# Retention state update for the decode samples: outer-product matmul over the full partition height, with the unused rows of both operands cleared

A Trainium2 kernel in raw Bass, reviewed for correctness before it was run.

## The reference

~~~python
import math
import jax, jax.numpy as jnp
from jax import lax
import numpy as np
D_MODEL = 1024
BATCH = 1
SEQ = 512
DEPTH = 2
DEC_BATCH = 8
DEC_SEQ = 1
PAST_LEN = 512
PAGE_SIZE = 128
N_SB_LAYERS = (DEPTH + 1) // 2
N_RET_LAYERS = DEPTH // 2
SB_HEADS = 8
SB_HEAD_DIM = 64
SB_WIDTH = SB_HEADS * SB_HEAD_DIM
QBLOCK = 128
SB_BIAS_INIT = -6.0
POOL_WINDOWS = (2, 4, 8, 16)
POOL_GROUP = 128
POOL_WIDTH = len(POOL_WINDOWS) * POOL_GROUP
POOL_BUF = max(POOL_WINDOWS) - 1
EVEN_IN = 3 * SB_WIDTH + POOL_WIDTH
EVEN_MIX = SB_WIDTH + POOL_WIDTH
RET_HEADS = 4
RET_QK_DIM = 256
RET_V_DIM = 512
RET_QK_WIDTH = RET_HEADS * RET_QK_DIM
RET_V_WIDTH = RET_HEADS * RET_V_DIM
ODD_IN = 2 * RET_QK_WIDTH + 2 * RET_V_WIDTH
RET_CHUNK = 128
ROPE_BASE = 10000.0
D_FF = 2816
N_SUB = 3
NORM_EPS = 1e-6
kernel_name = 'hybrid_stickbreak_pool_retention_step'
def rmsnorm(x, g):
    xf = x.astype(jnp.float32)
    y = xf * lax.rsqrt(jnp.mean(xf * xf, axis=-1, keepdims=True) + NORM_EPS)
    return (y * g.astype(jnp.float32)).astype(x.dtype)
def adaln_pre(x, m, g):
    return rmsnorm(x, g) * (1 + m[:, 1][:, None]) + m[:, 0][:, None]
def adaln_post(x, y, m, g, res_w):
    return x + res_w * m[:, 2][:, None] * rmsnorm(y, g)
def swiglu(h, w_in, w_out):
    gt, up = jnp.split(h @ w_in, 2, axis=-1)
    return (jax.nn.silu(gt) * up) @ w_out
def rotary(x, pos):
    half = x.shape[-1] // 2
    inv = ROPE_BASE ** (-jnp.arange(half, dtype=jnp.float32) / half)
    ang = pos[:, None] * inv[None, :]
    cos = jnp.cos(ang)[None, :, None, :]
    sin = jnp.sin(ang)[None, :, None, :]
    xf = x.astype(jnp.float32)
    x1, x2 = xf[..., :half], xf[..., half:]
    return jnp.concatenate([x1 * cos - x2 * sin, x1 * sin + x2 * cos], axis=-1).astype(x.dtype)
def stick_breaking(q, k, v, q_pos0, sb_bias):
    T = q.shape[1]
    scale = SB_HEAD_DIM ** -0.5
    bias = sb_bias.astype(jnp.float32)[None, :, None, None]
    outs = []
    for qs in range(0, T, QBLOCK):
        qe = min(qs + QBLOCK, T)
        kend = max(q_pos0 + qe - 1, 1)
        qb, kb, vb = q[:, qs:qe], k[:, :kend], v[:, :kend]
        q_pos = q_pos0 + jnp.arange(qs, qe)
        k_pos = jnp.arange(kend)
        mask = k_pos[None, :] < q_pos[:, None]
        z = jnp.einsum('bqhd,bkhd->bhqk', qb, kb).astype(jnp.float32) * scale + bias
        log_1m = jnp.where(mask, jax.nn.log_sigmoid(-z), 0.0)
        log_w = jax.nn.log_sigmoid(z) + lax.cumsum(log_1m, axis=3, reverse=True) - log_1m
        w = jnp.where(mask, jnp.exp(log_w), 0.0)
        outs.append(jnp.einsum('bhqk,bkhd->bqhd', w.astype(vb.dtype), vb))
    return jnp.concatenate(outs, axis=1)
def multiscale_pool(u_ext, n_new, pool_w, pool_scale):
    B, PT, C = u_ext.shape
    n_prev = PT - n_new
    cs = jnp.concatenate([jnp.zeros((B, 1, C), jnp.float32),
                          jnp.cumsum(u_ext.astype(jnp.float32), axis=1)], axis=1)
    end = n_prev + 1 + jnp.arange(n_new)
    cs_end = cs[:, end]
    means = []
    for gi, w in enumerate(POOL_WINDOWS):
        start = jnp.maximum(end - w, 0)
        cnt = (end - start).astype(jnp.float32)[None, :, None]
        lo, hi = gi * POOL_GROUP, (gi + 1) * POOL_GROUP
        means.append((cs_end[..., lo:hi] - cs[:, start, lo:hi]) / cnt)
    mean = jnp.concatenate(means, axis=-1)
    d = (mean - u_ext[:, n_prev:].astype(jnp.float32)).astype(u_ext.dtype)
    d = d.reshape(B, n_new, len(POOL_WINDOWS), POOL_GROUP)
    y = jnp.einsum('btgc,gcd->btgd', d, pool_w).reshape(B, n_new, POOL_WIDTH)
    return y * pool_scale
def even_mixer(h, w_in, sb_bias, pool_w, pool_scale, w_out, k_past, v_past, pool_buf):
    B, T, _ = h.shape
    q, k, v, u = jnp.split(h @ w_in, [SB_WIDTH, 2 * SB_WIDTH, 3 * SB_WIDTH], axis=-1)
    q = q.reshape(B, T, SB_HEADS, SB_HEAD_DIM)
    k = k.reshape(B, T, SB_HEADS, SB_HEAD_DIM)
    v = v.reshape(B, T, SB_HEADS, SB_HEAD_DIM)
    if k_past is None:
        k_all, v_all, u_ext, pos0 = k, v, u, 0
    else:
        k_all = jnp.concatenate([k_past.astype(k.dtype), k], axis=1)
        v_all = jnp.concatenate([v_past.astype(v.dtype), v], axis=1)
        u_ext = jnp.concatenate([pool_buf.astype(u.dtype), u], axis=1)
        pos0 = k_past.shape[1]
    o_sb = stick_breaking(q, k_all, v_all, pos0, sb_bias).reshape(B, T, SB_WIDTH)
    o_pool = multiscale_pool(u_ext, T, pool_w, pool_scale)
    y = jnp.concatenate([o_sb, o_pool], axis=-1) @ w_out
    return y, k, v, u_ext[:, -POOL_BUF:]
def retention_chunk(S, q, k, v, log_gamma):
    L = q.shape[1]
    i = jnp.arange(L, dtype=jnp.float32)
    diff = i[:, None] - i[None, :]
    decay = jnp.where(diff[None] >= 0,
                      jnp.exp(jnp.maximum(diff, 0.0)[None] * log_gamma[:, None, None]), 0.0)
    scores = jnp.einsum('blhd,bmhd->bhlm', q, k) * decay[None]
    intra = jnp.einsum('bhlm,bmhe->blhe', scores, v)
    cross = jnp.einsum('blhd,bhde->blhe', q, S) * jnp.exp((i[:, None] + 1.0) * log_gamma[None, :])[None, :, :, None]
    k_dec = k * jnp.exp((L - 1.0 - i)[:, None] * log_gamma[None, :])[None, :, :, None]
    S_new = jnp.exp(L * log_gamma)[None, :, None, None] * S + jnp.einsum('blhd,blhe->bhde', k_dec, v)
    return S_new, intra + cross
def retention_mixer(h, w_in, w_out, S0, pos0):
    B, T, _ = h.shape
    q, k, v, g = jnp.split(h @ w_in, [RET_QK_WIDTH, 2 * RET_QK_WIDTH, 2 * RET_QK_WIDTH + RET_V_WIDTH], axis=-1)
    pos = pos0 + jnp.arange(T, dtype=jnp.float32)
    q = rotary(q.reshape(B, T, RET_HEADS, RET_QK_DIM), pos).astype(jnp.float32)
    k = rotary(k.reshape(B, T, RET_HEADS, RET_QK_DIM), pos).astype(jnp.float32) * (RET_QK_DIM ** -0.5)
    v = v.reshape(B, T, RET_HEADS, RET_V_DIM).astype(jnp.float32)
    log_gamma = jnp.log(1.0 - jnp.exp2(-5.0 - jnp.arange(RET_HEADS, dtype=jnp.float32)))
    if S0 is None:
        S0 = jnp.zeros((B, RET_HEADS, RET_QK_DIM, RET_V_DIM), jnp.float32)
    else:
        S0 = S0.astype(jnp.float32)
    if T % RET_CHUNK == 0:
        nc = T // RET_CHUNK
        xs = tuple(jnp.moveaxis(a.reshape(B, nc, RET_CHUNK, a.shape[2], a.shape[3]), 1, 0) for a in (q, k, v))
        S, o = lax.scan(lambda s, inp: retention_chunk(s, inp[0], inp[1], inp[2], log_gamma), S0, xs)
        o = jnp.moveaxis(o, 0, 1).reshape(B, T, RET_HEADS, RET_V_DIM)
    else:
        S, o = retention_chunk(S0, q, k, v, log_gamma)
    mu = jnp.mean(o, axis=-1, keepdims=True)
    var = jnp.mean(jnp.square(o - mu), axis=-1, keepdims=True)
    o = ((o - mu) * lax.rsqrt(var + 1e-5)).reshape(B, T, RET_V_WIDTH).astype(h.dtype)
    return (o * jax.nn.silu(g)) @ w_out, S
def run_trunk(x, c, sb_past, pool_past, ret_past, pos0, params):
    (w_ada, b_ada, norm_pre, norm_post, ffn_w_in, ffn_w_out,
     w_in_even, sb_bias, pool_w, pool_scale, w_out_even, w_in_odd, w_out_odd) = params
    B = x.shape[0]
    cond = jax.nn.silu(c)
    new_k, new_v, new_pool, new_ret = [], [], [], []
    for l in range(DEPTH):
        mod = (cond @ w_ada[l] + b_ada[l]).reshape(B, N_SUB, 3, D_MODEL)
        h = adaln_pre(x, mod[:, 0], norm_pre[l, 0])
        x = adaln_post(x, swiglu(h, ffn_w_in[l, 0], ffn_w_out[l, 0]), mod[:, 0], norm_post[l, 0], 0.5)
        h = adaln_pre(x, mod[:, 1], norm_pre[l, 1])
        li = l // 2
        if l % 2 == 0:
            kp = None if sb_past is None else sb_past[li][0]
            vp = None if sb_past is None else sb_past[li][1]
            pb = None if pool_past is None else pool_past[li]
            y, k_new, v_new, buf = even_mixer(h, w_in_even[li], sb_bias[li], pool_w[li], pool_scale[li],
                                              w_out_even[li], kp, vp, pb)
            new_k.append(k_new)
            new_v.append(v_new)
            new_pool.append(buf)
        else:
            s0 = None if ret_past is None else ret_past[li]
            y, S = retention_mixer(h, w_in_odd[li], w_out_odd[li], s0, pos0)
            new_ret.append(S)
        x = adaln_post(x, y, mod[:, 1], norm_post[l, 1], 1.0)
        h = adaln_pre(x, mod[:, 2], norm_pre[l, 2])
        x = adaln_post(x, swiglu(h, ffn_w_in[l, 1], ffn_w_out[l, 1]), mod[:, 2], norm_post[l, 2], 0.5)
    return x, new_k, new_v, new_pool, new_ret
def setup_inputs(seed: int = 0) -> dict:
    key = jax.random.key(seed)
    ks = jax.random.split(key, 22)
    f32 = jnp.float32
    n_pages = PAST_LEN // PAGE_SIZE
    n_used = DEC_BATCH * n_pages
    n_phys = n_used + max(1, n_used // 4)
    nrm = lambda k, shape, s: jax.random.normal(k, shape, f32) * s
    page_table = jax.random.permutation(ks[8], n_phys)[:n_used].reshape(DEC_BATCH, n_pages).astype(jnp.int32)
    return {
        'x_prompt': nrm(ks[0], (BATCH, SEQ, D_MODEL), 1.0),
        'x_sample': nrm(ks[1], (DEC_BATCH, DEC_SEQ, D_MODEL), 1.0),
        'c_prompt': nrm(ks[2], (BATCH, D_MODEL), 1.0),
        'c_sample': nrm(ks[3], (DEC_BATCH, D_MODEL), 1.0),
        'cache_k': nrm(ks[4], (N_SB_LAYERS, n_phys, PAGE_SIZE, SB_HEADS, SB_HEAD_DIM), 1.0),
        'cache_v': nrm(ks[5], (N_SB_LAYERS, n_phys, PAGE_SIZE, SB_HEADS, SB_HEAD_DIM), 1.0),
        'state_pool': nrm(ks[6], (N_SB_LAYERS, DEC_BATCH, POOL_BUF, POOL_WIDTH), 1.0),
        'state_ret': nrm(ks[7], (N_RET_LAYERS, DEC_BATCH, RET_HEADS, RET_QK_DIM, RET_V_DIM), 0.5),
        'page_table': page_table,
        'w_ada': nrm(ks[9], (DEPTH, D_MODEL, N_SUB * 3 * D_MODEL), 0.5 * D_MODEL ** -0.5),
        'b_ada': nrm(ks[10], (DEPTH, N_SUB * 3 * D_MODEL), 0.01),
        'norm_pre': 1.0 + nrm(ks[11], (DEPTH, N_SUB, D_MODEL), 0.05),
        'norm_post': 1.0 + nrm(ks[12], (DEPTH, N_SUB, D_MODEL), 0.05),
        'ffn_w_in': nrm(ks[13], (DEPTH, 2, D_MODEL, 2 * D_FF), D_MODEL ** -0.5),
        'ffn_w_out': nrm(ks[14], (DEPTH, 2, D_FF, D_MODEL), D_FF ** -0.5),
        'w_in_even': nrm(ks[15], (N_SB_LAYERS, D_MODEL, EVEN_IN), D_MODEL ** -0.5),
        'sb_bias': SB_BIAS_INIT + nrm(ks[21], (N_SB_LAYERS, SB_HEADS), 0.1),
        'pool_w': nrm(ks[16], (N_SB_LAYERS, len(POOL_WINDOWS), POOL_GROUP, POOL_GROUP), POOL_GROUP ** -0.5),
        'pool_scale': 1.0 + nrm(ks[17], (N_SB_LAYERS, POOL_WIDTH), 0.1),
        'w_out_even': nrm(ks[18], (N_SB_LAYERS, EVEN_MIX, D_MODEL), EVEN_MIX ** -0.5),
        'w_in_odd': nrm(ks[19], (N_RET_LAYERS, D_MODEL, ODD_IN), D_MODEL ** -0.5),
        'w_out_odd': nrm(ks[20], (N_RET_LAYERS, RET_V_WIDTH, D_MODEL), RET_V_WIDTH ** -0.5),
    }
def reference(x_prompt, x_sample, c_prompt, c_sample, cache_k, cache_v, state_pool, state_ret,
              page_table, w_ada, b_ada, norm_pre, norm_post, ffn_w_in, ffn_w_out,
              w_in_even, sb_bias, pool_w, pool_scale, w_out_even, w_in_odd, w_out_odd):
    params = (w_ada, b_ada, norm_pre, norm_post, ffn_w_in, ffn_w_out,
              w_in_even, sb_bias, pool_w, pool_scale, w_out_even, w_in_odd, w_out_odd)
    db, n_pages = page_table.shape
    past_len = n_pages * cache_k.shape[2]
    y_prompt, kp, vp, pp, rp = run_trunk(x_prompt, c_prompt, None, None, None, 0, params)
    sb_past = []
    for li in range(N_SB_LAYERS):
        kg = cache_k[li][page_table].reshape(db, past_len, SB_HEADS, SB_HEAD_DIM)
        vg = cache_v[li][page_table].reshape(db, past_len, SB_HEADS, SB_HEAD_DIM)
        sb_past.append((kg, vg))
    pool_past = [state_pool[li] for li in range(N_SB_LAYERS)]
    ret_past = [state_ret[li] for li in range(N_RET_LAYERS)]
    y_sample, ks_, vs_, ps_, rs_ = run_trunk(x_sample, c_sample, sb_past, pool_past, ret_past, past_len, params)
    return (y_prompt, y_sample,
            jnp.stack(kp, 0), jnp.stack(vp, 0), jnp.stack(pp, 0), jnp.stack(rp, 0),
            jnp.stack(ks_, 0), jnp.stack(vs_, 0), jnp.stack(ps_, 0), jnp.stack(rs_, 0))
_drawn_inputs = setup_inputs
def setup_inputs(seed=0):
    import zlib
    import numpy as np
    out = dict(_drawn_inputs(seed))
    spreads = {}
    factors = {'sb_bias': 8.0}
    for name, (base, spread) in spreads.items():
        noise = np.random.default_rng([zlib.crc32(name.encode()), seed]).standard_normal(out[name].shape)
        drawn = base * np.exp(spread * noise) if base else spread * noise
        out[name] = __import__('jax').numpy.asarray(drawn.astype(out[name].dtype))
    for name, factor in factors.items():
        out[name] = (out[name] * factor).astype(out[name].dtype)
    return out
~~~

## The kernel before

This version passed the check below.

Parts that the change does not touch are left out, as marked.

~~~python
from contextlib import ExitStack
import concourse.bass as bass
from concourse import mybir
F32 = mybir.dt.float32
F32R = mybir.dt.float32r
I32 = mybir.dt.int32
ACT = mybir.ActivationFunctionType
ALU = mybir.AluOpType
AX = mybir.AxisListType
P = 128
DM = 1024
SEQ = 512
NS = 8
KC = DM // P
HP = SEQ // 2
HS = NS // 2
HT = HP + HS
FF = 2816
FC = FF // P
NB = 1 + NS
HEADS = 8
HD = 64
PAST = 512
PAGES = PAST // P
PHYS = 40
WINDOWS = (2, 4, 8, 16)
BUF = 15
RH = 4
RV = 512
VT = RV // P
EPS = 1e-6
ROOT_SET = "natural_log_exp_and_others"
LOG_SET = "natural_log"
EXP_SET = "exp_and_others"
SILU_SET = "silu_and_others"
W8 = 8 * P
W11 = 11 * P
PLAN = [("in0", 2 * FC, W8), ("out0", 16, W11), ("evin", 16, W8), ("evout", 8, W8),
        ("in1", 2 * FC, W8), ("out1", 16, W11), ("in2", 2 * FC, W8), ("out2", 16, W11),
        ("odin", 48, W8), ("odout", 16, W8), ("in3", 2 * FC, W8), ("out3", 16, W11)]
ROWS = {name: n for name, n, _ in PLAN}
WIDTH = {name: w for name, _, w in PLAN}
CHUNKS = 2 * 9 * KC
CGS = 32
INPUTS = ["in0", "evin", "in1", "in2", "odin", "in3"]
OUTPUTS = ["out0", "evout", "out1", "out2", "odout", "out3"]
PARTS = {"out0": 2, "evout": 1, "out1": 2, "out2": 2, "odout": 2, "out3": 2}
SUB = {name: b for b, name in enumerate(OUTPUTS)}
FIRST, SECOND, BOTH = slice(0, 1), slice(1, 2), slice(0, 2)
AHEAD = {"in0": 6, "evin": 12, "in1": 14, "in2": 14, "odin": 12, "in3": 14}
SHARED = {"out0": 2, "evout": 0, "out1": 2, "out2": 2, "odout": 2, "out3": 2}
# ... lines 52 to 58 left out
STEPS = {name: stage_steps(name) for name in ROWS}
# ... lines 60 to 63 left out
TOTAL = _p
STAGE_OF = [name for name in ROWS for _ in STEPS[name]]
FOLLOWS = {"evout": len(STEPS["evin"])}
# ... lines 67 to 82 left out
WEIGHT_FREE = [last_user(p, weight_at) for p in range(TOTAL)]
RAW_FREE = [last_user(p, raw_at) for p in range(TOTAL)]
RAW_COUNT = [16 * sum(raw_slot(q) == raw_slot(p) for q in range(p + 1)) for p in range(TOTAL)]
# ... lines 86 to 95 left out
SPAN = 10
PIECES = ("sum", "refine_y", "scale0", "add0", "square0", "scale1", "add1", "square1", "sum0", "sum1", "root",
          "refine_x", "norm0", "norm1", "shift0", "shift1", "split0", "split1")
TIGHT = dict(zip(PIECES, (0, 1, 1, 2, 2, 3, 4, 4, 3, 5, 5, 6, 6, 7, 6, 7, 8, 9)))
TAIL = dict(zip(PIECES, (0, 1, 1, 2, 2, 2, 3, 3, 4, 5, 5, 6, 6, 7, 7, 8, 9, 10)))
ROWS12 = dict(zip(PIECES, (0, 1, 1, 2, 2, 3, 4, 4, 4, 6, 6, 7, 7, 8, 8, 9, 10, 11)))
ROWS14 = dict(zip(PIECES, (0, 1, 2, 3, 3, 4, 5, 5, 5, 7, 7, 8, 9, 10, 10, 11, 12, 13)))
SLOTS = {(0, 0): TIGHT, (0, 1): TIGHT, (1, 0): TAIL, (1, 1): ROWS12, (2, 0): TIGHT, (2, 1): ROWS14, (3, 0): TAIL,
# ... lines 104 to 110 left out
CG = 32
GROUPS = CHUNKS // KC
# ... lines 113 to 145 left out
ADA, ADA_LOADS = ada_plan()
UNITS = []
# ... lines 148 to 152 left out
OD_FULL = 2 * AHEAD["odin"]
NBUF = 8
PHASE = 16
# ... lines 156 to 173 left out
BANK_JOB = bank_jobs()
BANK_RANK = {job: n for n, (_, job) in enumerate(sorted(BANK_JOB.items()))}
# ... lines 176 to 181 left out
STATE_PLACE = {n: u for u in range(PHASE * RH) for n in states_at(u)}
CROSS_AT = {}
# ... lines 184 to 188 left out
def decoder_step(nc, x_t, c_t, k_pages, v_pages, pool_past, ret_past, table, w_ada, b_ada, g_pre, g_post,
                 w_in, w_out, w_even, w_evout, w_odd, w_odout, bias_b, pool_w, pool_s, rope_c, rope_s, decay,
                 gammas, pool_r, rows, y_t, k_t, v_t, v_s, pool_p, pool_n, ret_p, ret_n):
    with ExitStack() as ctx:
        def sem(name):
            return ctx.enter_context(nc.semaphore(name))
# ... lines 195 to 206 left out
        X = sb("X", [KC, 2, HT])
        HH = sb("HH", [KC, 2, HT], F32R)
        low_at = top[0]
        HL = sb("HL", [KC, 2, HT], F32R)
        Y = at("Y", [KC, 2, HT], low_at)
        hi_at = low_at - size([KC, 2, HT])
        G_at = top[0]
        GH = sb("GH", [FC, 2, HT], F32R)
        GL = sb("GL", [FC, 2, HT], F32R)
        G_end = top[0]
        AFIRST = at("AFIRST", [16, W8], G_at)
        raw_base = top[0]
        RAW = sb("RAW", [3 * W8])
        WH = sb("WH", [3 * W8], F32R)
        WL = sb("WL", [3 * W8], F32R)
        ADS = sb("ADS", [2 * P])
        aw_at = top[0]
        AW = sb("AW", [2, W8])
        MOD = sb("MOD", [CHUNKS, NB])
        CS = at("CS", [KC, NB], G_at + size([16, W8]))
        CSP = sb("CSP", [KC, CG])
        SA1 = sb("SA1", [CHUNKS])
        SA2 = sb("SA2", [CHUNKS])
        ONES = sb("ONES", [P])
        acc_at = top[0]
        ACC = sb("ACC", [2, HT])
        QBM = at("QBM", [392], acc_at)
        HSE = at("HSE", [KC, 2 * NS], acc_at + size([392]), F32R)
        sq_at = top[0]
        SQ = sb("SQ", [2, 2, HT])
        sg_at = top[0]
        SG = sb("SG", [2, 2, HT])
        var_at = top[0]
        VAR = sb("VAR", [2, HT])
        RS = sb("RS", [2, HT])
        ns_at = top[0]
        NT = sb("NT", [2, HT])
        IDENT = sb("IDENT", [P])
        SR = at("SR", [2, RV], raw_base + size([2 * W8]))
        assert top[0] <= nc.sbuf_usable_end, (top[0], nc.sbuf_usable_end)
        GAIN = at("GAIN", [96], ns_at)
        G32 = SQ
        g = G_at
        OHA = at("OHA", [4, 2, HT], g, F32R)
        OLA = at("OLA", [4, 2, HT], g + size([4, 2, HT]), F32R)
        PAGE2 = at("PAGE2", [2, PAGES, 4 * P], g)
        ZR = at("ZR", [SEQ], g)
        ZN = at("ZN", [2, SEQ], g + size([SEQ]))
        u_at = g + size([8, 2, HT])
        UA = at("UA", [4, 16 + SEQ], u_at)
        UB = at("UB", [4, 16 + SEQ], u_at + size([4, 16 + SEQ]))
        chunk, row = size([2, HT]), size([16 + SEQ])
        OHB = [at(f"OHB{n}", [2, HT], u_at + o, F32R) for n, o in enumerate((3 * row, row, 0, 5 * row))]
        OLB = [at(f"OLB{n}", [2, HT], u_at + o, F32R) for n, o in enumerate((3 * row + chunk, 6 * row, 2 * row, 7 * row))]
        g = u_at + 8 * row
        QP = at("QP", [4, SEQ], g); g += size([4, SEQ])
        KP = at("KP", [4, SEQ], g); g += size([4, SEQ])
        VP = at("VP", [4, SEQ], g); g += size([4, SEQ])
        KV = at("KV", [2, PAGES, 4 * P], g); g += size([2, PAGES, 4 * P])
        QKVS = at("QKVS", [8, NS], g); g += size([8, NS])
        BIAS = at("BIAS", [16], g); g += 64
        TRI = at("TRI", [P], g); g += size([P])
        UP = at("UP", [4, 16 + SEQ], g); g += size([4, 16 + SEQ])
        US = at("US", [4, NS, 16], g); g += size([4, NS, 16])
        PWT = at("PWT", [4, P], g); g += size([4, P])
        RCP = at("RCP", [4, 16], g); g += size([4, 16])
        UD = at("UD", [4, NS], g); g += size([4, NS])
        OS = at("OS", [4, NS], g); g += size([4, NS])
        PSC = at("PSC", [4], g); g += 64
        PT = at("PT", [NS * PAGES], g, I32); g += size([32])
        assert g <= G_end, (g, G_end)
        LEN = [SEQ - P * j for j in range(4)]
        OFF = [sum(LEN[:j]) for j in range(4)]
        CAUSAL = sum(LEN)
        ZW = at("ZW", [SEQ], hi_at)
        VSR = at("VSR", [RV], hi_at + size([SEQ]))
        OSM = at("OSM", [RV], hi_at + size([SEQ]) + size([RV]))
        ZS = [at("ZA", [CAUSAL], sq_at)[:], at("ZB", [CAUSAL], low_at)[:]]
        SP = [at("SA", [CAUSAL], var_at)[:], at("SB", [CAUSAL], low_at + size([CAUSAL]))[:],
              at("SC3", [CAUSAL], low_at + 2 * size([CAUSAL]))[:]]
        PAGE = [KV[:, 0], KV[:, 1], PAGE2[:, 0], PAGE2[:, 1]]
        g = G_at
        O32 = at("O32", [16, 2, HT], g)
        OGL = at("OGL", [16, 2, HT], g, F32R); g += size([16, 2, HT])
        SGT = at("SGT", [4, 2, HT], g)
        QR = at("QR", [2, SEQ], g); g += size([2, SEQ])
        KR = at("KR", [2, SEQ], g); g += size([2, SEQ])
        QRS = at("QRS", [2, NS], g); g += size([2, NS])
        KRS = at("KRS", [2, NS], g); g += size([2, NS])
        OGHB = at("OGHB", [8, 2, HT], g, F32R)
        VR = at("VR", [4, RV], g); g += size([4, RV])
        KT = at("KT", [4, 2 * P], g); g += size([4, 2 * P])
        SC = at("SC", [CAUSAL], g); g += size([CAUSAL])
        OGHA = at("OGHA", [4, 2, HT], g, F32R)
        DEC = at("DEC", [SEQ], g); g += size([SEQ])
        COS = at("COS", [2, HT], g); g += size([2, HT])
        SIN = at("SIN", [2, HT], g); g += size([2, HT])
        TR = at("TR", [3, 2, HT], g); g += size([3, 2, HT])
        QM = at("QM", [2, NS * (CGS + 1)], g); g += (size([2, NS * (CGS + 1)]) + 63) // 64 * 64
        KDEC = at("KDEC", [RH, 4], g); g += 64
        RP = at("RP", [2, RV], g); g += size([2, RV])
        VX = at("VX", [RV], g, F32R); g += size([RV])
        VH = at("VH", [RV], ns_at, F32R)
        KX = at("KX", [2 * P], g, F32R); g += size([2 * P])
        KH = at("KH", [2 * P], g, F32R); g += size([2 * P])
        KMB = at("KMB", [4, 2 * P], g, F32R); g += size([4, 2 * P])
        KRR = at("KRR", [2, 2 * CGS], g); g += size([2, 2 * CGS])
        XO = at("XO", [RV], g); g += size([RV])
        HSR = at("HSR", [KC, 2 * CGS], g, F32R); g += size([KC, 2 * CGS])
        ROWT = at("ROWT", [12], g); g += 64
        XS = at("XS", [16], g); g += 64
        VM = at("VM", [2, 4], g); g += 64
        assert g <= G_end, (g, G_end)
        SR2 = at("SR2", [2, RV], sg_at)
        AS = at("AS", [4, RV], aw_at)
        STATE = [SR[:, 0, :], SR[:, 1, :], SR2[:, 0, :], SR2[:, 1, :]] + [AS[:, i, :] for i in range(4)]
        HHC, HLC = [HH[:, k] for k in range(KC)], [HL[:, k] for k in range(KC)]
        GHC, GLC = [GH[:, k] for k in range(FC)], [GL[:, k] for k in range(FC)]
        OHC = [OHA[:, k] for k in range(4)] + [t[:] for t in OHB]
        OLC = [OLA[:, k] for k in range(4)] + [t[:] for t in OLB]
        OGHC = [OGHA[:, c] for c in range(4)] + [OGHB[:, c] for c in range(8)] + [HH[:, e] for e in range(4)]
        OGLC = [OGL[:, c] for c in range(16)]
# ... lines 329 to 332 left out
        PS = [ctx.enter_context(nc.psum_tensor(f"PS{i}", [P, 2, 512], F32)) for i in range(4)]
        ST = PS[2]
        ADAP = PS[3]
# ... lines 336 to 370 left out
        EV = STEPS["evin"]
        EV_FULL = 2 * AHEAD["evin"]
# ... lines 373 to 666 left out
        def even_dve(dve, split_lo, ada_evac, clear_acc, add_y, boundary):
            TREE = ((UP, UA), (UA, UB), (UB, UA), (UA, UB))
# ... lines 669 to 838 left out
                ada_evac("evout", q)
                if hs == SECOND:
                    boundary(2, 0, q - 8)
            for k in range(8, SPAN):
                boundary(2, 0, k)
        def even_pool(pool):
            def mask(h, ready, done):
                pool.wait_ge(ready, h + 1)
                for j in range(4):
                    m = SP[h % 3][:, OFF[j]:OFF[j] + P]
                    last = nc.gpsimd.affine_select(out=m, in_=m, pattern=[[1, P]], compare_op=ALU.is_gt, fill=0.0,
                                                   base=0, channel_multiplier=-1)
                last.then_inc(done, 1)
            def pages(src, b, n):
                for p in range(PAGES):
                    at_ = b * PAGES + p
                    row = pool.value_load(PT[0:1, at_:at_ + 1], min_val=0, max_val=PHYS - 1)
                    pool.dma_start(PAGE[n][:, p, :], src[bass.ds(row, 1)].rearrange(
                        "o p n -> (o p) n")).then_inc(kv_in[n], 16)
            pool.wait_ge(unit_done, POS["evin"])
            nc.gpsimd.memset(TRI[:], 1.0).then_inc(ident_ok, 1)
            pool.wait_ge(ident_ok, 2)
            nc.gpsimd.affine_select(out=TRI[:], in_=TRI[:], pattern=[[-1, P]], compare_op=ALU.is_ge, fill=0.0,
                                    base=0, channel_multiplier=1).then_inc(ident_ok, 1)
            pool.wait_ge(ev_in, 96)
            for q in range(4):
                if q >= 2:
                    pool.wait_ge(kv_used, q - 1)
                for n in range(2):
                    pages(k_pages, 2 * q + n, 2 * (q % 2) + n)
            pool.wait_ge(kv_used, 3)
            for n in range(2):
                pages(v_pages, n, n)
            mask(0, sp_done, sp_ok)
            mask(1, sp_done, sp_ok)
            mask(0, w_done, w_ok)
            for h in range(HEADS):
                if h + 2 < HEADS:
                    mask(h + 2, sp_done, sp_ok)
                if h + 1 < HEADS:
                    mask(h + 1, w_done, w_ok)
                if h % 2 == 0 and h < 6:
                    pool.wait_ge(kv_used, 4 + h // 2 + 1)
                    for n in range(2):
                        pages(v_pages, h + 2 + n, n)
        od_in = sem("od_in"); dec_in = sem("dec_in")
        rot = sem("rot"); turn_half = sem("turn_half"); rot_step = sem("rot_step")
        krr_ready = sem("krr_ready"); hsr_ok = sem("hsr_ok"); qm_zero = sem("qm_zero"); qm_ready = sem("qm_ready")
        v_done = sem("v_done"); v_evac = sem("v_evac"); g_evac = sem("g_evac")
        bank_done = sem("bank_done"); bank_free = sem("bank_free")
        row_step = sem("row_step"); kx_ready = sem("kx_ready"); vx_ready = sem("vx_ready"); kmb_ready = sem("kmb_ready")
        st_in = [sem(f"st_in{i}") for i in range(NBUF)]
        st_out = [sem(f"st_out{i}") for i in range(NBUF)]
        outer_done = sem("outer_done"); st_new = sem("st_new"); cross_done = sem("cross_done")
        x_free = sem("x_free"); x_step = sem("x_step"); xv_ready = sem("xv_ready"); xr_ready = sem("xr_ready"); x_ln = sem("x_ln")
        xo_ready = sem("xo_ready"); o_rows = sem("o_rows")
        vm_ok = sem("vm_ok"); v_cent = sem("v_cent"); sq_sum = sem("sq_sum"); o_norm = sem("o_norm"); gated = sem("gated")
        rp_out = sem("rp_out"); ogh_ready = sem("ogh_ready"); ogl_ready = sem("ogl_ready")
        OD = STEPS["odin"]
        GAMMA = [1.0 - 2.0 ** (-5 - h) for h in range(RH)]
        def last_of(what, h, n):
            return BANK_RANK[what, h, n] + 1
        def odd_sp(sp, load):
            for i in range(len(OD)):
                load("odin", i)
                if i == 3:
                    sp.wait_ge(unit_done, POS["odin"])
                    for dst, src in ((COS[:], rope_c), (SIN[:], rope_s), (KDEC[:], gammas), (ROWT[:], rows)):
                        sp.dma_start(dst, src).then_inc(od_in, 16)
                h = (i - OD_FULL) // 8 + 1
                if i == AHEAD["odin"]:
                    sp.dma_start(DEC[:], decay[0]).then_inc(dec_in, 16)
                elif i >= OD_FULL and (i - OD_FULL) % 8 == 2 and h < RH:
                    sp.wait_ge(bank_free, last_of("scores", h - 1, 2))
                    sp.dma_start(DEC[:], decay[h]).then_inc(dec_in, 16)
            for i in range(len(STEPS["odout"])):
                if i == 2:
                    for n in range(2):
                        sp.wait_ge(st_out[n], 16 * PHASE * RH // NBUF)
                    sp.wait_ge(cross_done, PHASE * RH)
                load("odout", i)
        def odd_pe(pe, products, ada_step, stats):
            B = PS[2][:, 0, :]
            def outer(n):
                h, b, d = state_of(n)
                pe.wait_ge(kmb_ready, NS * h + b + 1)
                if n % PHASE == 0:
                    pe.wait_ge(vx_ready, h + 1)
                after(pe, st_new, n)
                nc.tensor.matmul(PS[2][:, 1, :], KMB[0:2 * CGS, b % 4, d * P:(d + 1) * P], VX[0:2 * CGS, :],
                                 start=True, stop=True).then_inc(outer_done, 1)
            def cross(q):
                for n in range(4 * q, 4 * q + 4):
                    h, b, d = state_of(n)
                    j = b % 4
                    if n % PHASE == 0:
                        pe.wait_ge(qm_ready, h + 1)
                        after(pe, x_free, h)
                    if n % 4 == 0:
                        pe.wait_ge(st_new, n + 4)
                    nc.tensor.matmul(PS[3][CGS * j:CGS * j + CGS, 1, :], QM[:, d, CGS * b:CGS * b + CGS],
                                     STATE[n % NBUF], start=(b < 4 and d == 0), stop=(b >= 4 and d == 1),
                                     tile_position=(0, CGS * j)).then_inc(cross_done, 1)
            def bank(u):
                if u not in BANK_JOB:
                    return
                what, h, n = BANK_JOB[u]
                after(pe, bank_free, BANK_RANK[what, h, n])
                if what == "kt":
                    pe.wait_ge(rot, 2 * h + 4)
                    for t in (2 * n, 2 * n + 1):
                        for d in range(2):
                            last = nc.tensor.transpose(PS[2][:, 0, (2 * (t % 2) + d) * P:(2 * (t % 2) + d + 1) * P],
                                                       KR[:, d, t * P:(t + 1) * P], IDENT[:])
                elif what == "scores":
                    for j in ((0,), (1,), (2, 3))[n]:
                        c = 2 * P if j == 3 else 0
                        for d in range(2):
                            last = nc.tensor.matmul(PS[2][:, 0, c:c + LEN[j]], KR[:, d, j * P:(j + 1) * P],
                                                    QR[:, d, j * P:SEQ], start=(d == 0), stop=(d == 1))
                elif what == "keys":
                    pe.wait_ge(krr_ready, h + 1)
                    for d in range(2):
                        last = nc.tensor.matmul(PS[2][0:2 * CGS, 0, d * P:(d + 1) * P], KRR[:, d, :], IDENT[:],
                                                start=True, stop=True)
                elif what == "state":
                    pe.wait_ge(v_evac, 4 * h + 4)
                    for j in range(4):
                        last = nc.tensor.matmul(B, KT[:, j, n * P:(n + 1) * P], VR[:, j, :],
                                                start=(j == 0), stop=(j == 3))
                elif what == "mix":
                    pe.wait_ge(v_cent, 4 * h + 4)
                    for j in range(4):
                        last = nc.tensor.matmul(PS[2][:, 0, j * P:SEQ], VR[:, j, n * P:(n + 1) * P],
                                                SC[:, OFF[j]:OFF[j] + LEN[j]], start=(j == 0), stop=(j == 3))
                elif what == "norm":
                    pe.wait_ge(sq_sum, 3 * h + 3)
                    last = nc.tensor.matmul(B, ONES[:], ACC[:, :, 0:HP], start=True, stop=True)
                else:
                    pe.wait_ge(xo_ready, h + 1)
                    for e in range(4):
                        last = nc.tensor.transpose(PS[2][:, 0, e * P:(e + 1) * P], XO[:, e * P:(e + 1) * P], IDENT[:])
                last.then_inc(bank_done, 1)
            def side(u):
                for q in CROSS_AT.get(u, []):
                    cross(q)
                for n in states_at(u)[:1]:
                    outer(n)
                bank(u)
                for n in states_at(u)[1:]:
                    outer(n)
            def values(i, h, j, hs):
                p = POS["odin"] + i
                at_ = weight_at(p)
                full = hs == BOTH
                pe.wait_ge(lo_done, p + 1)
                if hs.stop == 2:
                    if j == 0:
                        pe.wait_ge(hsr_ok, 1)
                        pe.wait_ge(vx_ready, h) if h else pe.wait_ge(mod_ready, 17)
                    for kk in range(2):
                        k, w0 = 2 * j + kk, at_ + kk * RV
                        for w, n in (((WH, 2), (WL, 1)), ((WL, 1), (WH, 2)))[kk]:
                            nc.tensor.matmul(PS[3][0:CGS * n, 0, :], HSR[:, k, 0:CGS * n], w[:, w0:w0 + RV],
                                             start=(j + kk == 0 and n == 2), stop=(j == 3 and kk == 1 and n == 2))
                if j == 0:
                    pe.wait_ge(turn_half, 2 if hs == FIRST else 2 * h + 4)
                    if hs == SECOND:
                        pe.wait_ge(g_evac, 4)
                tiles = range(2 * hs.start, 2 * hs.stop)
                for tt in tiles:
                    if full and tt == 2:
                        side(place(i, 0))
                        if j == 0:
                            pe.wait_ge(rot, 2 * h + 4)
                    for kk in range(2):
                        k, w0 = 2 * j + kk, at_ + kk * RV
                        for t, (w, src) in enumerate(((WH, HHC), (WH, HLC), (WL, HHC))):
                            last = nc.tensor.matmul(PS[tt // 2 if full else 0][:, tt % 2, :],
# ... lines 1018 to 1072 left out
        def odd_act(act, split_hi, evac_y, rsqrt, load_blocks, table, boundary):
            def key_rows(h, b):
                act.wait_ge(kx_ready, h + 1)
                after(act, outer_done, PHASE * h + 8 * (b // 4 - 1) + 5 + b % 4)
                nc.scalar.activation(KMB[0:2 * CGS, b % 4, :], KX[0:2 * CGS, :].bitcast(F32), ACT.Copy,
                                     scale=ROWT[0:2 * CGS, 4 + b:5 + b]).then_inc(kmb_ready, 1)
            def bank(u):
                if u not in BANK_JOB:
# ... lines 1081 to 1182 left out
        def odd_dve(dve, split_lo, ada_evac, clear_acc, add_y, refine, boundary):
# ... lines 1184 to 1211 left out
            def pack_samples():
                for x in range(2):
                    dve.wait_ge(h_ready[x], 2 * 4 + 2)
                for n, src in enumerate((HH, HL)):
                    for x in range(2):
                        dst = HSR[:, :, n * CGS:(n + 1) * CGS].rearrange("p k (o x s) -> p k o x s", x=2, s=HS)[:, :, :, x, :]
                        from_ = src[:, :, x:x + 1, HP:HT].to_broadcast([P, KC, CGS // NS, HS])
                        last = nc.vector.tensor_copy(dst, from_)
                last.then_inc(hsr_ok, 1)
            def pack_keys(h):
                dve.wait_ge(rot, 2 * h + 4)
                for d in range(2):
                    last = nc.vector.tensor_copy(KRR[:, d, :].rearrange("p (o b) -> p o b", b=NS),
                                                 KRS[:, d:d + 1, :].to_broadcast([P, 2 * CGS // NS, NS]))
                last.then_inc(krr_ready, 1)
            def step(instruction):
# ... lines 1228 to 1230 left out
            def high_low_rows(dst, high, src, n, c):
                step(nc.vector.tensor_copy(high[0:2 * CGS, :], src[0:2 * CGS, 0:n]))
                step(nc.vector.tensor_scalar(dst[0:2 * CGS, :], high[0:2 * CGS, :].bitcast(F32), ROWT[0:2 * CGS, c + 1:c + 2], None,
                                             ALU.mult))
                return nc.vector.scalar_tensor_tensor(dst[0:2 * CGS, :], src[0:2 * CGS, 0:n], ROWT[0:2 * CGS, c:c + 1],
                                                      dst[0:2 * CGS, :].bitcast(F32), ALU.mult, ALU.add)
            def value_rows(h):
                dve.wait_ge(od_in, 64)
                dve.wait_ge(unit_done, POS["odin"] + (20 if h == 0 else OD_FULL + 8 * h))
                after(dve, outer_done, PHASE * h)
                high_low_rows(VX, VH, PS[3][:, 0, :], RV, 2).then_inc(vx_ready, 1)
            def query_rows(h):
                if h == 0:
# ... lines 1244 to 1246 left out
                after(dve, cross_done, PHASE * h)
                nc.vector.tensor_copy(QM[:].rearrange("p d (b r) -> p d b r", r=CGS + 1)[:, :, :, 0],
                                      QRS[:]).then_inc(qm_ready, 1)
            def update(n):
# ... lines 1251 to 1288 left out
                dve.wait_ge(x_step, 5 * h + 5)
                nc.vector.tensor_scalar(XO[:], XO[:], XS[:, 6:7], f, ALU.subtract, ALU.mult).then_inc(xo_ready, 1)
            def bank(u):
                if u not in BANK_JOB:
                    return
                what, h, n = BANK_JOB[u]
                if what == "scores":
                    if n == 0:
                        dve.wait_ge(dec_in, 16 * (h + 1))
                    dve.wait_ge(bank_done, last_of(what, h, n))
                    for j in ((0,), (1,), (2, 3))[n]:
                        c = 2 * P if j == 3 else 0
                        last = nc.vector.tensor_tensor(SC[:, OFF[j]:OFF[j] + LEN[j]], PS[2][:, 0, c:c + LEN[j]],
                                                       DEC[:, 0:LEN[j]], ALU.mult)
                    last.then_inc(bank_free, 1)
                elif what == "keys":
                    dve.wait_ge(od_in, 64)
                    after(dve, kmb_ready, NS * h)
                    dve.wait_ge(bank_done, last_of(what, h, n))
                    step(high_low_rows(KX, KH, PS[2][:, 0, :], 2 * P, 0))
                    dve.sem_inc(kx_ready, 1)
                    dve.sem_inc(bank_free, 1)
                elif what == "norm":
                    dve.wait_ge(bank_done, last_of(what, h, n))
                    nc.vector.tensor_scalar(VAR[:, :, 0:HP], halves(PS[2][:, 0, :]), 1.0 / RV, 1e-5, ALU.mult,
                                            ALU.add).then_inc(var_ok, 1)
                    dve.wait_ge(var_ok, 18 + h + 1)
                    dve.sem_inc(bank_free, 1)
                elif what == "turn":
                    dve.wait_ge(bank_done, last_of(what, h, n))
                    turned = PS[2][:, 0, :].rearrange("p (e c) -> p e c", e=4)
                    dst = O32[:, 12:16] if h == 0 else O32[:, 4 * h:4 * h + 4]
                    for x in range(2):
                        last = nc.vector.tensor_copy(dst[:, :, x, HP:HT],
                                                     turned[:, :, HS * x:HS * x + 3 * (CGS + 1) + 1:CGS + 1])
                    last.then_inc(o_rows, 1)
                    dve.wait_ge(o_rows, h + 1)
                    dve.sem_inc(bank_free, 1)
            def gate(h, e):
                dve.wait_ge(g_evac, 8 if h == 0 else 8 + 4 * (h - 1) + e + 1)
                dve.wait_ge(o_norm, 4 * h + e + 1)
                dve.wait_ge(o_rows, h + 1)
                nc.vector.tensor_tensor(O32[:, 4 * h + e], o_of(h, e), s_of(h, e), ALU.mult).then_inc(gated, 1)
            def low_out(c):
                dve.wait_ge(ogh_ready, c + 1)
                nc.vector.tensor_tensor(OGLC[c], O32[:, c], OGHC[c].bitcast(F32), ALU.subtract).then_inc(ogl_ready, 1)
            GATES = {22: ((0, 0), (0, 1)), 23: ((0, 2), (0, 3)), 69: ((3, 0),), 70: ((3, 1), (3, 2)), 71: ((3, 3),)}
            for e in range(4):
                GATES[50 + 2 * e], GATES[58 + 2 * e] = ((1, e),), ((2, e),)
            def side(u):
                h, r = divmod(u, PHASE)
                if u >= 0:
                    if r == 0 and h:
                        rows_out(h - 1)
                    if r == 0 and h < RH:
                        query_rows(h)
                    if r == 2 and h:
                        rows_norm(h - 1)
                for n in states_at(u)[:1]:
                    update(n)
                bank(u)
                for n in states_at(u)[1:]:
                    update(n)
                if r == 15 and -1 <= h < RH - 1:
                    value_rows(h + 1)
                if u >= 0 and h < RH:
                    if r == 4:
                        center(h)
                    if r in (7, 8, 9):
                        add_square(h, r - 6)
                    if r == 11:
                        refine(18 + h, BOTH, HP)
                    if r in (12, 13):
                        for e in (2 * (r - 12), 2 * (r - 12) + 1):
                            normalize(h, e)
                for pair in GATES.get(u, ()):
                    gate(*pair)
                if 60 <= u < 72:
                    low_out(u - 60)
            for i, (r, hs) in enumerate(OD):
                h, what, j = UNITS[r]
                full = hs == BOTH
                m = 0 if hs == FIRST else h + 1
                p = POS["odin"] + i
                split_lo(p + 2)
                if i == 0:
                    dve.wait_ge(od_in, 64)
                if i == AHEAD["odin"]:
                    pack_samples()
                if full:
                    side(place(i, 0))
                if what in "qk":
                    dve.wait_ge(unit_done, p + 1)
                    turn("qk".index(what), m, j, hs)
                    if what == "k" and j == 1 and hs != FIRST:
                        pack_keys(h)
                if hs == FIRST:
                    boundary(4, 1, i)
                else:
                    side(place(i, 1))
            for c in range(12, 16):
                low_out(c)
            clear_acc(4)
            for i, (r, hs) in enumerate(STEPS["odout"]):
                split_lo(POS["odout"] + i + 2)
                if r % 2:
                    add_y("odout", i, i // 2, r // 2, hs)
                ada_evac("odout", i)
                if hs == SECOND:
                    boundary(5, 0, i - 16)
        def odd_pool(pool):
            def row_of(n):
                h, b, d = state_of(n)
                return (h * NS + b) * 2 + d
            def state_in(n):
                pool.dma_start(STATE[n % NBUF], ret_past[row_of(n)]).then_inc(st_in[n % NBUF], 16)
            pool.wait_ge(lo_done, POS["odin"] + AHEAD["odin"])
            pool.wait_ge(h_ready[1], 2 * 4 + 1)
            pool.wait_ge(ada_mm, 2 + KC * 17)
            for n in range(NBUF):
                state_in(n)
            for n in range(PHASE * RH):
                pool.wait_ge(st_new, n + 1)
                pool.dma_start(ret_n[row_of(n)], STATE[n % NBUF]).then_inc(st_out[n % NBUF], 16)
                m = n - 3
                if m >= 0 and m + NBUF < PHASE * RH:
                    pool.wait_ge(st_out[m % NBUF], 16 * (m // NBUF + 1))
                    pool.wait_ge(cross_done, m + 1)
                    state_in(m + NBUF)
        block = ctx.enter_context(nc.Block())
        unit_src = {}
        for name, n, w in PLAN:
            if name[:2] == "in":
                unit_src[name] = (w_in, int(name[2]) * 2 * FC)
            elif name[:3] == "out":
                unit_src[name] = (w_out, int(name[3]) * 16)
            else:
                unit_src[name] = ({"evin": w_even, "evout": w_evout, "odin": w_odd, "odout": w_odout}[name], 0)
        @block.sync
        def _(sp):
            def load(name, i):
                p = POS[name] + i
                src, first = unit_src[name]
                w = WIDTH[name]
                after(sp, lo_done, RAW_FREE[p])
                sp.dma_start(RAW[:, raw_at(p):raw_at(p) + w],
                             src[first + STEPS[name][i][0]]).then_inc(raw_in[raw_slot(p)], 16)
            def load_all(name):
                for i in range(len(STEPS[name])):
                    load(name, i)
            sp.dma_start(CS[:], c_t).then_inc(c_in, 16)
            sp.dma_start(SA1[:], b_ada).then_inc(tab_in, 16)
            sp.dma_start(GAIN[:, 0:48], g_pre).then_inc(tab_in, 16)
            sp.dma_start(GAIN[:, 48:96], g_post).then_inc(tab_in, 16)
            sp.dma_start(X[:], x_t).then_inc(x_in, 16)
            for q in range(4):
                sp.dma_start(AFIRST[:, 4 * q:4 * q + 4, :],
                             w_ada[4 * q:4 * q + 4].rearrange("c p n -> p c n")).then_inc(first_in[q], 16)
            load_all("in0")
            load_all("out0")
            even_sp(sp, load)
            load_all("in1")
            load_all("out1")
            load_all("in2")
            load_all("out2")
            odd_sp(sp, load)
            load_all("in3")
            load_all("out3")
            sp.wait_ge(out_done, 96)
            sp.wait_ge(rp_out, 32 * RH)
            for q in st_out:
                sp.wait_ge(q, 16 * PHASE * RH // NBUF)
            sp.wait_ge(y_out, 16 * 4)
        @block.tensor
        def _(pe):
            def ada_block(c, w):
                g, k = c // KC, c % KC
                if k == 0 and g:
                    pe.wait_ge(mod_ready, g)
# ... lines 1468 to 1873 left out
_F = 4
def kernel(x_prompt, x_sample, c_prompt, c_sample, cache_k, cache_v, state_pool, state_ret, page_table, w_ada,
# ... lines 1876 to 1921 left out
    arrays = {
# ... lines 1923 to 1939 left out
        "bias_b": np.concatenate([np.broadcast_to(np_(sb_bias)[0][None], (P, HEADS)),
                                  np.broadcast_to(np.tile(np_(sb_bias)[0], P // HEADS)[:, None], (P, 8))], axis=1),
# ... lines 1942 to 1954 left out
    args = [nc.dram_tensor(n, a.shape, mybir.dt.from_np(a.dtype), kind="ExternalInput").ap() for n, a in arrays.items()]
    args += [nc.dram_tensor(f"out_{n}", shape, F32, kind="ExternalOutput").ap() for n, shape in outs.items()]
# ... lines 1957 to 1975 left out
~~~

## The change

The outer products that update the retention state contract only 64 packed rows of `KMB` and `VX`. This version lets the matmul contract all 128 partitions, so that it is an ordinary full-height product. The 64 rows that carry no data are set to zero once on the vector engine, next to `pack_samples()`, so they add nothing to the sum. The per-head writers still refill only the lower 64 rows.

~~~diff
--- before.py
+++ after.py
@@ -924,9 +924,9 @@
                 pe.wait_ge(kmb_ready, NS * h + b + 1)
                 if n % PHASE == 0:
                     pe.wait_ge(vx_ready, h + 1)
                 after(pe, st_new, n)
-                nc.tensor.matmul(PS[2][:, 1, :], KMB[0:2 * CGS, b % 4, d * P:(d + 1) * P], VX[0:2 * CGS, :],
+                nc.tensor.matmul(PS[2][:, 1, :], KMB[:, b % 4, d * P:(d + 1) * P], VX[:],
                                  start=True, stop=True).then_inc(outer_done, 1)
             def cross(q):
                 for n in range(4 * q, 4 * q + 4):
                     h, b, d = state_of(n)
@@ -1374,8 +1374,10 @@
                 if i == 0:
                     dve.wait_ge(od_in, 64)
                 if i == AHEAD["odin"]:
                     pack_samples()
+                    nc.vector.memset(KMB[2 * CGS:P].bitcast(F32), 0.0)
+                    nc.vector.memset(VX[2 * CGS:P, :].bitcast(F32), 0.0)
                 if full:
                     side(place(i, 0))
                 if what in "qk":
                     dve.wait_ge(unit_done, p + 1)
~~~

## The check

The check is the build for the chip, then a run in the instruction-level simulator with its race detector on. The run must end, and the outputs must be finite and agree with the reference within bounds. The ways it can end:

A. it passes
B. a data race: two accesses to the same memory (SBUF, PSUM or DRAM) that nothing orders, a PSUM bank conflict among them
C. a semaphore race: a wait that different increments can meet, or an increment or clear that is not ordered with a wait and can change what the wait sees
D. deadlock or hang: instructions wait on each other for ever, whether the build finds the cycle, the simulator stops, or the run times out
E. NaN or inf turns up in an output or on the way
F. wrong values: finite, but they differ from the reference by more than the check allows
G. a read of memory that was never written or still holds another tile's data, or an access out of bounds
H. the build refuses the kernel: no space, an operand or instruction that the hardware rules do not allow, or a check of the builder such as low-precision accumulation
I. the chip stops the program with an error

## The review, before the run

**Initialisation of the new rows.** The matmul now reads `KMB[:, b % 4, ...]` and `VX[:]`.
- Rows 0–63 of `VX` come from `high_low_rows(VX, ...)`. Rows 0–63 of `KMB` come from the activation in `key_rows`.
- Rows 64–127 come only from the two memsets. `KMB[2 * CGS:P]` covers all four `b % 4` slots and all 256 columns, and `VX[2 * CGS:P, :]` covers all 512.
- Both factors are zero there, so no NaN or stale value survives.
- No visible writer touches the upper rows afterwards, so clearing them once serves all four heads.

**Placement in time.** The memsets run once, at `i == AHEAD["odin"]`, which is 12. The first `value_rows(0)` comes from `side(-1)`, since `divmod(-1, 16)` is `(-1, 15)`. That falls at the end of the SECOND steps, before the BOTH steps that begin at `OD_FULL = 24`. The memsets are therefore earlier in the DVE's program.

**Ordering to PE.**
- `VX`: memset, then the later DVE instruction with `.then_inc(vx_ready, 1)`, then `pe.wait_ge(vx_ready, h + 1)` at `n % PHASE == 0`.
- `KMB`: memset, then `step(high_low_rows(KX, ...))`, `dve.sem_inc(kx_ready, 1)`, ACT's `wait_ge(kx_ready, h + 1)`, and `kmb_ready` to PE.
- Both chains need a later DVE completion to cover earlier DVE work. The passing version already relies on this: in `pack_samples` only the last of four copies increments `hsr_ok`.

**Memory used before.** `VX` and `KMB` lie over `GL`. With plain byte sizes, `VX` starts 77,728 bytes into G and `KMB` 81,824. `GL` starts at 45,760 with 2,080 bytes a chunk, so they cover parts of chunks 15–16 and 17–19.
- PE read those chunks in `out2`. SP waits `unit_done, POS["odin"]` before the `od_in` loads, and the DVE waits `od_in >= 64` at `i == 0`. The DVE is thus behind every `out2` matmul long before step 12.
- `pack_samples` also waits for both `h_ready` values.

**Memory shared within odin.** `OGHB` covers only `VR`, `KT` and part of `SC`. `OGHA` covers `DEC`, `COS`, `SIN` and part of `TR`. `VX`, `KX`, `KH` and `KMB` have separate offsets. The later `GL` writes of `in3` already had to follow these outer products for rows 0–63, and the same order serves the upper rows.

**Semaphores.** No increment or wait changes. `hsr_ok` is incremented before the memsets, so PE's wait on it gains nothing. The memsets only add DVE time, and no cyclic wait appears.

**PSUM.** The output is still all 128 partitions of `PS[2][:, 1, :]`, 512 float32 columns in one bank, with `start=True, stop=True`. The `st_new` guard is unchanged.

**Shapes.** lhsT is [128, 128] and rhs is [128, 512], so the contraction heights match. The memsets start at partition 64 and cover 64 partitions. They have no SBUF inputs, so no quadrant mismatch between inputs arises.

**Numerics.** The extra 64 products are exact zeros, so the state update is the same sum.

**Least trusted place.** It is `.bitcast(F32)` on the memset outputs. `KMB` and `VX` are `F32R` matmul operands, and every other visible writer of them writes through the `F32R` type. A builder that demands that every producer of a float32r operand round to float32r could refuse a float32 memset. Zero is unchanged by rounding, and the bitcast keeps element size and shape, so nothing is wrong in value. No shown rule forbids it, and this risk is the one not closed by a visible line.

Chances: A 76%, B 4%, C 1%, D 1%, E 1%, F 2%, G 2%, H 12%, I 1%.

Forecast: A

## The result

The version passed the check. It also gave the right result on a Trainium2 chip.

## An earlier try

An earlier version of this change was refused by the build:

~~~text
AssertionError: memset: ap has dtype dt.float32r, which MEMSET cannot write (the compiler back end fails NEFF generation with NCC_IXCG864, an ISA check); memset a float32 bitcast of the access pattern instead, ap.bitcast(dt.float32), which fills it with the constant's float32 bits (a float32r matmul truncates the low 12 mantissa bits of whatever the tile holds)
  line 1959, in kernel: decoder_step(nc, *args)
  line 1692, in decoder_step: @block.vector
  line 1859, in _: odd_dve(dve, split_lo, ada_evac, clear_acc, add_y, refine, boundary)
  line 1378, in odd_dve: nc.vector.memset(KMB[2 * CGS:P], 0.0)
~~~

From that version to this one:

~~~diff
--- before.py
+++ after.py
@@ -1369,20 +1369,20 @@
                 h, what, j = UNITS[r]
                 full = hs == BOTH
                 m = 0 if hs == FIRST else h + 1
                 p = POS["odin"] + i
                 split_lo(p + 2)
                 if i == 0:
                     dve.wait_ge(od_in, 64)
                 if i == AHEAD["odin"]:
                     pack_samples()
-                    nc.vector.memset(KMB[2 * CGS:P], 0.0)
-                    nc.vector.memset(VX[2 * CGS:P, :], 0.0)
+                    nc.vector.memset(KMB[2 * CGS:P].bitcast(F32), 0.0)
+                    nc.vector.memset(VX[2 * CGS:P, :].bitcast(F32), 0.0)
                 if full:
                     side(place(i, 0))
                 if what in "qk":
                     dve.wait_ge(unit_done, p + 1)
                     turn("qk".index(what), m, j, hs)
                     if what == "k" and j == 1 and hs != FIRST:
                         pack_keys(h)
                 if hs == FIRST:
                     boundary(4, 1, i)
~~~

## Which parts matter

Each of these was run through the same check:

- the change without its part at lines 928 to 928 (from `nc.tensor.matmul(PS[2][:, 1, :], KMB[0:2 * CGS, b % 4, d * P:(d + 1) *`) of the kernel before: passed the check
- the change without its part at lines 1378 to 1378 (from `if full:`) of the kernel before: read memory that it had not written, or went out of bounds ("RuntimeError: Attempt to read data for sbuf tensor KMB_139 (id: 96) accessed memory that's potentially conflicting with /   - GL_54 (line 197, ")

## Why

**What the wider matmul needs.** The outer product now reads `KMB[:, b % 4, d * P:(d + 1) * P]` and `VX[:]` over 128 partitions. The writers shown still fill only rows 0–63: `KMB[0:2 * CGS, b % 4, :]` in `key_rows`, and `dst[0:2 * CGS, :]` in `high_low_rows`. Rows 64–127 therefore depend on the two new memsets alone.

The run with the memsets left out confirms this. The wider matmul by itself was stopped because reading `KMB` touched memory "potentially conflicting with" `GL`. `VX` and `KMB` lie inside the bytes of `GL`, so the upper rows still belonged to the earlier tensor. That run stopped with `KMB` named. Whether `VX` alone would also be refused was not run, although it lies over `GL` in the same way.

**Coverage.** `KMB[2 * CGS:P]` slices only the partition dimension, so it clears all four `b % 4` slots and all 256 columns. `VX[2 * CGS:P, :]` clears all 512 columns. No writer shown touches these rows again during the retention stage, so one clearing serves all four heads. Clearing a single slot would have left the other three unwritten (not run).

**Memset before read.** Both memsets run on the vector engine at `i == AHEAD["odin"]`, ahead of any `side(...)` call in that trip. `value_rows(0)` is reached from `side` with u = -1 and ends in `.then_inc(vx_ready, 1)`. It is a later vector instruction. The first outer product passes `pe.wait_ge(vx_ready, h + 1)` with h = 0, and all later ones follow it in PE order.

The memsets carry no increment of their own. They rely on a later vector completion standing for earlier ones. The Trainium skill's PSUM page says the VectorE queue is strict FIFO and that increments attached to an engine instruction fire at its completion. The race detector accepted this order.

**Memset after the old tenant.** The feed-forward stage before this one used `GL`. The sync engine waits `sp.wait_ge(unit_done, POS["odin"])` before the `od_in` loads, and the vector engine waits `dve.wait_ge(od_in, 64)` at `i == 0`. Step 12 comes later in the same program. Memsets placed before that wait would have had nothing shown to keep them from racing PE's reads of `GL` (not run).

**The next tenant.** The stage `in3` uses `GL` again. Its writers had to follow the outer products already, for rows 0–63. The passing run shows that this order holds for the upper rows too; the lines themselves are left out.

**Numbers.** The upper rows add 64 products of zero by zero. The output is still one bank, `PS[2][:, 1, :]`, as a single group with `start=True, stop=True`.

**The dtype.** The earlier try wrote `nc.vector.memset(KMB[2 * CGS:P], 0.0)` on a float32r view, and the build refused it because MEMSET cannot write that dtype. Its message asks for `ap.bitcast(dt.float32)`, which is exactly what this version does. Zero loses nothing when a float32r matmul truncates low mantissa bits.

**Which part carries the risk.** With the matmul left at 64 rows and the memsets kept, the check passed. The memsets alone thus did no harm in this check, and the run without them shows that the wider read needs at least the one on `KMB`.

**Not settled.** No run clears only one operand, and no run moves the memsets to another step. The speed effect of the change is not shown.

## On a chip

This version also gave the right result on a Trainium2 chip, as reported above. A simulator pass alone leaves open whether the order that carries the memsets to PE, through a later vector completion with no increment of their own, holds at every chip timing; the strict FIFO and completion rule on the Trainium skill's PSUM page supports it, and a single good chip run does not prove it for all timings.

## The review in hindsight

The forecast was right. The deciding step was "Rows 64–127 come only from the two memsets", followed by tracing the memsets through `vx_ready` and `kx_ready` to PE. The run with the memsets left out bears out that dependence, and its message names the overlap with `GL` that the review had worked out from byte offsets.

The place the review trusted least turned out to be sound. The review feared that a builder "could refuse a float32 memset" of a float32r operand and put 12% on H for that reason. The builder's rule is the opposite: the earlier try shows that the float32r view is refused and the float32 bitcast is the accepted form. No line in the code shown would have settled this, so leaving the risk open was fair, but the bitcast was the safe half of the pair.

## What to carry to other kernels

When a matmul's contraction is widened to more partitions, list who writes the added rows of both operands. If the existing writers fill only part of the height, the rest must be written in every slot before the first read, as the refused read of `KMB` shows; here both operands are cleared there, so that those rows add nothing to the sum. Check that the clearing comes after the bytes' earlier user is done, and that a wait of the reader covers it: here the event waited for is the completion of a later instruction on the engine that clears. An event from another engine that has not itself waited for such a completion, or one raised before the clearing, would not order it. A memset of a float32r tile must not be issued on the float32r view, because the build refuses MEMSET there; the message asks for a float32 bitcast instead, and that passed here.
